# A change to a kernel

A Trainium2 kernel in Tile for eight cores. Each change is traced through the code before it is run; then its result is given, and at the end why.

## The inputs

From the reference program:

~~~python
D_MODEL = 1024
BATCH = 1
SEQ = 2048
DEPTH = 1
GRID_W = 64
NA_HEADS = 8
NA_HEAD_DIM = 64
NA_WIDTH = NA_HEADS * NA_HEAD_DIM
NA_ROWS = 8
NA_COLS = 16
RET_HEADS = 4
RET_QK_DIM = 64
RET_V_DIM = 2 * RET_QK_DIM
RET_QK_WIDTH = RET_HEADS * RET_QK_DIM
RET_V_WIDTH = RET_HEADS * RET_V_DIM
RET_CHUNK = 128
ROPE_BASE = 10000.0
MIX_WIDTH = NA_WIDTH + RET_V_WIDTH
IN_WIDTH = 3 * NA_WIDTH + 2 * RET_QK_WIDTH + 2 * RET_V_WIDTH
D_FF = 4 * D_MODEL
EPS = 1e-6
NEG = -1e30
kernel_name = 'hybrid_natten_retention_encoder'
F32 = jnp.float32
_drawn_inputs = setup_float32
def setup_float32(seed: int = 0) -> dict:
    key = jax.random.key(0)
    ks = jax.random.split(key, 12)
    base_decay = -(5.0 + jnp.arange(RET_HEADS, dtype=F32)) * float(np.log(2.0))
    x = jax.random.normal(ks[0], (BATCH, SEQ, D_MODEL), F32)
    w_in = jax.random.normal(ks[1], (DEPTH, D_MODEL, IN_WIDTH), F32) * D_MODEL ** -0.5
    w_out = jax.random.normal(ks[2], (DEPTH, MIX_WIDTH, D_MODEL), F32) * MIX_WIDTH ** -0.5
    na_rpb = jax.random.normal(ks[3], (DEPTH, NA_HEADS, 2 * NA_ROWS - 1, 2 * NA_COLS - 1), F32) * 0.02
    ret_decay_fwd = base_decay[None] + 0.05 * jax.random.normal(ks[4], (DEPTH, RET_HEADS), F32)
    ret_decay_bwd = base_decay[None] + 0.05 * jax.random.normal(ks[5], (DEPTH, RET_HEADS), F32)
    ret_norm_gain = 1.0 + 0.02 * jax.random.normal(ks[6], (DEPTH, RET_V_WIDTH), F32)
    norm_mix = 1.0 + 0.02 * jax.random.normal(ks[7], (DEPTH, D_MODEL), F32)
    norm_mlp = 1.0 + 0.02 * jax.random.normal(ks[8], (DEPTH, D_MODEL), F32)
    w_up = jax.random.normal(ks[9], (DEPTH, D_MODEL, D_FF), F32) * D_MODEL ** -0.5
    w_down = jax.random.normal(ks[10], (DEPTH, D_FF, D_MODEL), F32) * D_FF ** -0.5
    norm_final = 1.0 + 0.02 * jax.random.normal(ks[11], (D_MODEL,), F32)
    return {'x': x, 'w_in': w_in, 'w_out': w_out, 'na_rpb': na_rpb,
            'ret_decay_fwd': ret_decay_fwd, 'ret_decay_bwd': ret_decay_bwd,
            'ret_norm_gain': ret_norm_gain, 'norm_mix': norm_mix, 'norm_mlp': norm_mlp,
            'w_up': w_up, 'w_down': w_down, 'norm_final': norm_final}
def setup_float32(seed=0):
    import zlib
    import numpy as np
    out = dict(_drawn_inputs(seed))
    spreads = {}
    factors = {'na_rpb': 45.176,
     'ret_norm_gain': 6.505,
     'norm_mix': 3.152,
     'norm_mlp': 10.913,
     'norm_final': 7.988}
    for name, (base, spread) in spreads.items():
        noise = np.random.default_rng([zlib.crc32(name.encode()), seed]).standard_normal(out[name].shape)
        drawn = base * np.exp(spread * noise) if base else spread * noise
        out[name] = __import__('jax').numpy.asarray(drawn.astype(out[name].dtype))
    for name, factor in factors.items():
        out[name] = (out[name] * factor).astype(out[name].dtype)
    return out
def setup_inputs():
    return {k: jnp.asarray(v).astype(jnp.bfloat16) for k, v in setup_float32(0).items()}
~~~

## The kernel

This version passes the check below.

~~~python
import numpy as np
import ml_dtypes
import concourse.bass as bass
import concourse.tile as tile
from concourse import mybir
from concourse.libnrt import (PhysicalAddress, get_dma_mask_from_physical,
                               logical_to_physical_core_id)
F32 = mybir.dt.float32
BF16 = mybir.dt.bfloat16
ALU = mybir.AluOpType
ACTF = mybir.ActivationFunctionType
GROUPS = [list(range(8))]
NEG = -1e30
EPS = 1e-6
PADF, TW, HW_ = 32, 40, 672
def input_shard_spec():
    return {"x": (None, ("core_a", "core_b", "hbm"), None)}
def _row0(core, t):
    return 3 if core == 0 else 0 if core == 7 else 2 * t
def _consts():
    bf = ml_dtypes.bfloat16
    eye = np.eye(128, dtype=np.float32)
    flip = eye.reshape(4, 32, 128)[:, ::-1].reshape(128, 128)
    ident = np.concatenate([eye, flip], 1).astype(bf)
    mask = np.zeros((8, 2, 2, 2, 2, 32, 9, 40), np.float32)
    for c in range(8):
        for t in range(2):
            for hf in range(2):
                for ri in range(2):
                    rs = min(max(4 * c + 2 * t + ri - 4, 0), 24)
                    gr = 4 * c - 4 + _row0(c, t) + np.arange(9)
                    rv = (gr >= rs) & (gr < rs + 8)
                    cq = 32 * hf + np.arange(32)
                    lo = np.clip(cq - 8, 0, 48)
                    kc = 24 * hf + np.arange(40)
                    cv = (kc[None] >= lo[:, None]) & (kc[None] < lo[:, None] + 16)
                    ok = (rv[None, :, None] & cv[:, None, :])[::-1]
                    mask[c, t, hf, ri] = np.where(ok, 0.0, NEG)[None]
    mask = mask.reshape(8, 2, 2, 128, 360).transpose(0, 3, 1, 2, 4).astype(bf)
    pos = np.arange(2048, dtype=np.float64)
    inv = 1.0 / (10000.0 ** (np.arange(0, 64, 2) / 64.0))
    ang = pos[:, None] * inv[None]
    cs = np.stack([np.cos(ang), np.sin(ang)], 1)
    rope = np.stack([cs, cs * 0.125], 1).astype(np.float32)
    rope = rope.reshape(8, 2, 128, 2, 2, 32).transpose(0, 2, 1, 3, 4, 5).reshape(8, 128, 256)
    i = np.arange(128)
    ri_ = np.maximum(i[None, :] - i[:, None], 0)
    rj_ = np.maximum(i[:, None] - i[None, :], 0)
    cols = np.zeros((128, 16), np.float32)
    cols[:, 0], cols[:, 1] = i + 1, 128 - i
    cols[:, 2], cols[:, 3] = 127 - i, i
    f = i < 64
    cols[:, 4] = np.where(f, 128, 0)
    cols[:, 5] = np.where(f, 0, 128)
    cols[:, 6] = f
    cols[:, 7] = ~f
    cols[:, 8] = -0.5
    cols[:, 9], cols[:, 10] = 255 - i, 128 + i
    cst = np.concatenate([ri_, rj_, cols], 1).astype(np.float32)
    em = np.zeros((8, 128, 2, 8), np.float32)
    for c in range(8):
        for s in range(8):
            if s < c:
                em[c, :64, 0, s] = 256 * (c - 1 - s)
                em[c, :64, 1, s] = 1
            if s > c:
                em[c, 64:, 0, s] = 256 * (s - c - 1)
                em[c, 64:, 1, s] = 1
    percore = np.concatenate([rope, em.reshape(8, 128, 16)], 2).astype(np.float32)
    return ident, mask, cst, percore
def _chip_info(cache, arm):
    rank = arm.logical % 8
    key = (arm.node_id_4, arm.logical - rank)
    if key not in cache:
        pas = [PhysicalAddress.from_phys(logical_to_physical_core_id(key[1] + r, arm.node_id_4), node_id=arm.node_id_4)
               for r in range(8)]
        mask = 0xFFFF
        for a in pas:
            for b in pas:
                mask &= get_dma_mask_from_physical(a.phys, b.phys)
        cache[key] = (pas, mask)
    pas, mask = cache[key]
    assert pas[rank] == arm.pa
    return rank, pas, mask
NENG = 8
def kernel(tc, ins, outs):
    nc = tc.nc
    x, w_in, w_out, w_up, w_down = ins["x"], ins["w_in"], ins["w_out"], ins["w_up"], ins["w_down"]
    out = outs[0]
    ident_np, mask_np, cst_np, percore_np = _consts()
    ident_d = nc.inline_tensor(ident_np, name="identc")
    mask_d = nc.inline_tensor(mask_np, name="maskc")
    cst_d = nc.inline_tensor(cst_np, name="cstc")
    percore_d = nc.inline_tensor(percore_np, name="percorec")
    pid = nc.partition_id()
    first, last = (8 - pid) >> 3, (pid + 1) >> 3
    row0 = (first * 3, first + 2 - last * 2)
    POOL = mybir.EngineType.Pool
    cache = {}
    from contextlib import ExitStack
    with ExitStack() as es:
        cp = es.enter_context(tc.tile_pool(name="cp", bufs=1))
        wp = es.enter_context(tc.tile_pool(name="wp", bufs=7))
        psA = es.enter_context(tc.tile_pool(name="psA", bufs=4, space=bass.MemoryType.PSUM))
        psB = es.enter_context(tc.tile_pool(name="psB", bufs=2, space=bass.MemoryType.PSUM))
        psC = es.enter_context(tc.tile_pool(name="psC", bufs=2, space=bass.MemoryType.PSUM))
        dp = es.enter_context(tc.tile_pool(name="dp", bufs=1, space=bass.MemoryType.DRAM))
        es.enter_context(tc.manual_schedule(engines={POOL, mybir.EngineType.SP}))
        ees = es.enter_context(ExitStack())
        ep = ees.enter_context(tc.tile_pool(name="ep", bufs=1))
        wk = ees.enter_context(tc.tile_pool(name="wk", bufs=2))
        wk3 = ees.enter_context(tc.tile_pool(name="wk3", bufs=4))
        KEEP = {"gmf", "ident", "gmix", "xt", "fing", "junk", "mT", "epst", "xs", "hT", "diag"}
        def T(shape, dt, name):
            return (cp if name in KEEP else ep).tile(shape, dt, name=name)
        def PS(pool, tag, cols=512, dt=F32):
            return pool.tile([128, cols], dt, name=tag, tag=tag)
        head = ExitStack()
        head.enter_context(tc.manual_schedule())
        nc.scalar.preload_act_table_set("natural_log_exp_and_others")
        xt = T([128, 2, 1024], BF16, "xt")
        xv = x[0].rearrange("(t p) d -> p t d", p=128)
        nc.sync.dma_start(out=xt[:, 0, :], in_=xv[:, 0, :])
        nc.scalar.dma_start(out=xt[:, 1, :], in_=xv[:, 1, :])
        wv = w_in[0].rearrange("(k p) n -> p k n", p=128)
        def wtile():
            return wp.tile([128, 8, 512], BF16, name="wch", tag="wch")
        identt = T([128, 256], BF16, "ident")
        nc.sync.dma_start(out=identt[:], in_=ident_d[:])
        ident, flip = identt[:, 0:128], identt[:, 128:256]
        gmix = T([128, 16], BF16, "gmix")
        gmf = T([128, 8], F32, "gmf")
        nc.scalar.dma_start(out=gmix[:, 0:8], in_=ins["norm_mix"][0].rearrange("(k p) -> p k", p=128))
        w_g = {}
        for g in (1, 3, 2, 0, 4, 5):
            w_g[g] = wtile()
        for hh in range(2):
            nc.sync.dma_start(out=w_g[1][:, :, hh * 256:(hh + 1) * 256], in_=wv[:, :, 512 + hh * 256:512 + (hh + 1) * 256])
        epst = T([128, 1], F32, "epst")
        rps = T([8, HW_], BF16, "rps")
        nc.vector.memset(rps[:], 0.0)
        nc.vector.memset(epst[:], EPS)
        nc.gpsimd.dma_start(
            out=rps[:, PADF:PADF + 600].rearrange("h (r c) -> h r c", c=TW)[:, :, 0:31],
            in_=ins["na_rpb"][0])
        kwin = T([128, 12, 4, 64], BF16, "kwin")
        vw = [T([120, 2, 3, 520], BF16, f"vw{t}") for t in range(2)]
        sall = T([128, 8, 512], BF16, "sall")
        ces = ExitStack()
        cc = ces.enter_context(tc.collective(replica_groups=GROUPS, shared_outs=[kwin[:], vw[0][:], vw[1][:], sall[:]], sems=4))
        ksem, vsem, vsem1, ssem = cc.sems
        cst = T([128, 272], F32, "cst")
        nc.gpsimd.dma_start(out=cst[:], in_=cst_d[:])
        rpd = dp.tile([8, HW_], BF16, name="rpd")
        nc.gpsimd.dma_start(out=rpd[:], in_=rps[:])
        brw = [T([128, 4, 368], BF16, f"brw{t}") for t in range(2)]
        def load_brw(t):
            first_row = row0[t] + (3 - 2 * t)
            for ri in range(2):
                for par in range(2):
                    base = rpd[par:par + 1, bass.ds((first_row - ri) * TW + (PADF + 15 - 8 - 31), 8)]
                    src = bass.AP(tensor=base.tensor, offset=base.offset, ap=[[1, 32], [2 * HW_, 4], [1, 368]])
                    p0 = ri * 64 + par * 32
                    nc.sync.dma_start(out=brw[t][p0:p0 + 32, :, :], in_=src)
        for g in (3, 2):
            nc.gpsimd.memset(w_g[g][:, 0, 0:1], 0.0)
            nc.sync.dma_start(out=w_g[g][:], in_=wv[:, :, g * 512:(g + 1) * 512])
            if g == 3:
                load_brw(0)
        z12 = T([128, 12], BF16, "z12")
        nc.gpsimd.dma_start(out=z12[:, 0:4], in_=ins["ret_decay_fwd"][0:1, :].broadcast_to([128, 4]))
        nc.gpsimd.dma_start(out=z12[:, 4:8], in_=ins["ret_decay_bwd"][0:1, :].broadcast_to([128, 4]))
        pcs = T([128, 272], F32, "pcs")
        nc.gpsimd.dma_start(out=pcs[:], in_=percore_d[bass.ds(pid, 1), :, :].rearrange("o p f -> (o p) f"))
        mT = T([128, 8, 256], BF16, "mT")
        vt = T([128, 2, 8, 65], BF16, "vt")
        nc.gpsimd.memset(vt[:], 1.0)
        qz = T([128, 4, 2, 4, 2, 32], BF16, "qz")
        nc.gpsimd.memset(qz[:], 0.0)
        kvm = T([128, 2, 512], BF16, "kvm")
        qpad = T([128, 2, 2, 2, 128], BF16, "qpad")
        mask = T([128, 2, 2, 360], BF16, "mask")
        nc.gpsimd.dma_start(out=mask[:], in_=mask_d[bass.ds(pid, 1), :, :, :, :].rearrange("o p t h f -> (o p) t h f"))
        bias = T([128, 4, 4, 360], BF16, "bias")
        hT = T([128, 8, 256], BF16, "hT")
        ss = T([128, 2], F32, "ss")
        rstd = T([128, 2], F32, "rstd")
        xs = T([128, 2, 1024], BF16, "xs")
        junk = T([128, 1024], BF16, "junk")
        def transpose_1024(src, dst, t, goff, split=False):
            for h2 in range(2):
                pt = PS(psC, "pt", 1024, BF16)
                for k in range(4):
                    c0 = (4 * h2 + k) * 128
                    nc.tensor.transpose(pt[:, k * 128:(k + 1) * 128], src[:, c0:c0 + 128], ident[:])
                if split and h2 == 1:
                    for k in range(4):
                        nc.scalar.activation(out=dst[:, 4 + k, t * 128:(t + 1) * 128], in_=pt[:, k * 128:(k + 1) * 128], func=ACTF.Copy,
                                             scale=gmf[:, 4 + k:5 + k])
                    continue
                ks = slice(4 * h2, 4 * h2 + 4)
                nc.vector.tensor_tensor(out=dst[:, ks, t * 128:(t + 1) * 128], in0=pt[:, 0:512].rearrange("p (k c) -> p k c", k=4),
                                        in1=gmix[:, goff + 4 * h2:goff + 4 * h2 + 4].unsqueeze(2).broadcast_to([128, 4, 128]), op=ALU.mult)
        for t in range(2):
            nc.scalar.activation(out=junk[:], in_=xt[:, t, :], func=ACTF.Square, accum_out=ss[:, t:t + 1])
            nc.scalar.activation(out=rstd[:, t:t + 1], in_=ss[:, t:t + 1], func=ACTF.Ln, scale=1.0 / 1024, bias=epst[:])
            nc.scalar.activation(out=rstd[:, t:t + 1], in_=rstd[:, t:t + 1], func=ACTF.Exp, scale=-0.5)
            nc.vector.tensor_scalar(out=xs[:, t, :], in0=xt[:, t, :], scalar1=rstd[:, t:t + 1], scalar2=None, op0=ALU.mult)
        nc.vector.tensor_copy(out=gmf[:], in_=gmix[:, 0:8])
        for t in range(2):
            transpose_1024(xs[:, t, :], hT, t, 0, split=True)
        lg = T([128, 12], F32, "lg")
        nc.vector.tensor_copy(out=z12[0:64, 8:12], in_=z12[0:64, 0:4])
        nc.vector.tensor_copy(out=z12[64:128, 8:12], in_=z12[64:128, 4:8])
        nc.scalar.activation(out=lg[:], in_=z12[:], func=ACTF.Exp)
        nc.scalar.activation(out=lg[:], in_=lg[:], func=ACTF.Ln, scale=-1.0, bias=1.0)
        xz = T([128, 3, 4, 2], F32, "xz")
        for j, c in enumerate((256, 257, 265, 259, 258, 266)):
            nc.vector.tensor_scalar(out=xz[:, j // 2, :, j % 2], in0=lg[:, 4 * (j % 2):4 * (j % 2) + 4], scalar1=cst[:, c:c + 1],
                                    scalar2=None, op0=ALU.mult)
        a01 = T([128, 2, 4], F32, "a01")
        for j in range(2):
            nc.vector.tensor_scalar(out=a01[:, j, :], in0=lg[:, 8:12], scalar1=cst[:, 260 + j:261 + j], scalar2=None, op0=ALU.mult)
        nc.scalar.activation(out=xz[:], in_=xz[:], func=ACTF.Exp)
        nc.scalar.activation(out=a01[:], in_=a01[:], func=ACTF.Exp)
        dmat = T([128, 4, 128], F32, "dmat")
        raw = T([128, 2, 2, 4, 2, 32], F32, "raw")
        dtmp = raw[:, 0].rearrange("p q h c d -> p (q h c d)").rearrange("p (h e) -> p h e", h=4)
        for dst, c0, l0 in ((dmat[:], 0, 0), (dtmp, 128, 4)):
            nc.gpsimd.tensor_tensor(out=dst, in0=cst[:, c0:c0 + 128].unsqueeze(1).broadcast_to([128, 4, 128]),
                                    in1=lg[:, l0:l0 + 4].unsqueeze(2).broadcast_to([128, 4, 128]), op=ALU.mult)
        nc.gpsimd.tensor_tensor(out=dmat[:], in0=dmat[:], in1=dtmp, op=ALU.add)
        wst = T([128, 4, 8], F32, "wst")
        nc.vector.tensor_tensor(out=wst[:], in0=pcs[:, 256:264].unsqueeze(1).broadcast_to([128, 4, 8]),
                                in1=lg[:, 8:12].unsqueeze(2).broadcast_to([128, 4, 8]), op=ALU.mult)
        qkr = T([128, 2, 2, 4, 64], BF16, "qkr")
        qx = T([128, 2, 4, 2, 64], BF16, "qx")
        kz = T([128, 2, 4, 2, 64], BF16, "kz")
        rope = pcs[:, 0:256].rearrange("p (t q c d) -> p t q c d", t=2, q=2, c=2)
        kzb = T([128, 2, 4, 64], BF16, "kzb")
        def rope_part(eng, kind, dst):
            m = T([128, 4, 2, 4, 32], F32, f"ropem{kind}")
            cosb = rope[:, :, kind, 0, :].unsqueeze(2).broadcast_to([128, 2, 4, 32])
            sinb = rope[:, :, kind, 1, :].unsqueeze(2).broadcast_to([128, 2, 4, 32])
            x1, x2 = raw[:, :, kind, :, 0, :], raw[:, :, kind, :, 1, :]
            eng.tensor_tensor(out=m[:, 0], in0=x1, in1=cosb, op=ALU.mult)
            eng.tensor_tensor(out=m[:, 1], in0=x2, in1=sinb, op=ALU.mult)
            yield 0
            eng.tensor_tensor(out=m[:, 2], in0=x1, in1=sinb, op=ALU.mult)
            eng.tensor_tensor(out=m[:, 3], in0=x2, in1=cosb, op=ALU.mult)
            yield 0
            qv = qkr[:, kind].rearrange("p t h (c d) -> p t h c d", c=2)
            eng.tensor_tensor(out=qv[:, :, :, 0, :], in0=m[:, 0], in1=m[:, 1], op=ALU.subtract)
            eng.tensor_tensor(out=qv[:, :, :, 1, :], in0=m[:, 2], in1=m[:, 3], op=ALU.add)
            yield 0
            for t in range(2):
                eng.tensor_tensor(
                    out=dst[:, t], in0=qkr[:, kind, t].unsqueeze(2).broadcast_to([128, 4, 2, 64]),
                    in1=xz[:, kind * (1 + t)].unsqueeze(3).broadcast_to([128, 4, 2, 64]), op=ALU.mult)
                if kind == 1:
                    eng.tensor_tensor(out=kzb[:, t], in0=qkr[:, 1, t], in1=xz[:, 2 - t, :, t].unsqueeze(2).broadcast_to([128, 4, 64]), op=ALU.mult)
                yield 0
        def featmajor(g, f2):
            pa = PS(psA, "pa")
            for fi in range(2):
                f = f2 * 2 + fi
                for k in range(8):
                    nc.tensor.matmul(pa[:, fi * 256:(fi + 1) * 256], lhsT=w_g[g][:, k, f * 128:(f + 1) * 128], rhs=hT[:, k, :],
                                     start=(k == 0), stop=(k == 7))
            return pa
        def tokmajor(g, t):
            pa = PS(psA, "pa")
            for k in range(8):
                nc.tensor.matmul(pa[:], lhsT=hT[:, k, t * 128:(t + 1) * 128], rhs=w_g[g][:, k, :], start=(k == 0), stop=(k == 7))
            return pa
        kown = T([128, 4, 4, 64], BF16, "kown")
        for f2 in range(2):
            pav = featmajor(1, f2)[:].rearrange("p (a r c) -> p a r c", a=2, r=4)
            nc.scalar.copy(out=kown[:, :, f2 * 2:f2 * 2 + 2, :].rearrange("p r a c -> p a r c"), in_=pav)
            nc.vector.tensor_copy(out=kwin[:, 4:8, f2 * 2:f2 * 2 + 2, :].rearrange("p r a c -> p a r c"), in_=pav)
        for arm in tc.SwitchCoreId([POOL], n=512):
            rank, pas, msk = _chip_info(cache, arm)
            to = ((8, pas[(rank - 1) % 8]), (0, pas[(rank + 1) % 8]))
            assert bin(msk).count("1") == NENG
            cc.remote_dma_fused([bass.RemoteDMATransfer(
                dma_engine_mask=msk, srcs=[kown[:]],
                dsts=[bass.Dst(kwin[:, r:r + 4], rid=p.rid, pnc=p.pnc, write_sem=ksem.sem) for r, p in to])])
        nc.gpsimd.memset(w_g[0][:, 0, 0:1], 0.0)
        nc.sync.dma_start(out=w_g[0][:], in_=wv[:, :, 0:512])
        load_brw(1)
        nc.sync.dma_start(out=w_g[4][:], in_=wv[:, :, 4 * 512:5 * 512])
        nc.scalar.activation(out=wst[:], in_=wst[:], func=ACTF.Exp)
        nc.vector.tensor_tensor(out=wst[:], in0=wst[:], in1=pcs[:, 264:272].unsqueeze(1).broadcast_to([128, 4, 8]), op=ALU.mult)
        diag = T([128, 32, 128], BF16, "diag")
        def mkdiag(lo, hi):
            nc.gpsimd.tensor_tensor(out=diag[:, lo:hi], in0=ident.unsqueeze(1).broadcast_to([128, hi - lo, 128]),
                                    in1=wst[:].rearrange("p h s -> p (h s)")[:, lo:hi].unsqueeze(2).broadcast_to([128, hi - lo, 128]), op=ALU.mult)
        nc.gpsimd.memset(qpad[:], 0.0)
        nc.gpsimd.memset(kvm[:], 0.0)
        mkdiag(0, 32)
        for t in range(2):
            pa = tokmajor(3, t)
            nc.scalar.copy(out=raw[:, t].rearrange("p q h c d -> p (q h c d)"), in_=pa[:])
        nc.scalar.activation(out=dmat[:], in_=dmat[:], func=ACTF.Exp)
        for _ in rope_part(nc.vector, 1, kz):
            pass
        for t in range(2):
            pa = tokmajor(2, t)
            nc.scalar.copy(out=vt[:, t, :, 0:64], in_=pa[:].rearrange("p (h d) -> p h d", h=8))
        for arm in tc.SwitchCoreId([POOL], n=512):
            rank, pas, msk = _chip_info(cache, arm)
            for t, sem in ((0, vsem), (1, vsem1)):
                pieces = []
                for lr in range(4):
                    for hf in range(2):
                        src = vt[(lr % 2) * 64 + 24 * hf:(lr % 2) * 64 + 24 * hf + 40, lr // 2].rearrange("p h d -> p (h d)")
                        dsts = []
                        for dd in (-1, 0, 1):
                            to = (rank + dd) % 8
                            k = 4 + lr - 4 * dd - _row0(to, t)
                            if 0 <= k < 9:
                                dsts.append(bass.Dst(vw[t][(k % 3) * 40:(k % 3) * 40 + 40, hf, k // 3, :], rid=pas[to].rid, pnc=pas[to].pnc, write_sem=sem.sem))
                        if dsts:
                            pieces.append(([bass.Src(src)], dsts))
                cc.remote_dma_fused([bass.RemoteDMATransfer(dma_engine_mask=msk, pieces=pieces)])
        def add_bias(eng, u):
            t, hf = divmod(u, 2)
            eng.tensor_tensor(out=bias[:, u], in0=brw[t][:, :, 8 - 8 * hf:368 - 8 * hf],
                              in1=mask[:, t, hf].unsqueeze(1).broadcast_to([128, 4, 360]), op=ALU.add)
        nc.gpsimd.memset(w_g[5][:, 0, 0:1], 0.0)
        nc.sync.dma_start(out=w_g[5][:], in_=wv[:, :, 5 * 512:6 * 512])
        cc.wait_inc(ksem, 2 * NENG, acquire=[kwin[:, 0:4], kwin[:, 8:12]])
        cc.wait_inc(vsem, 3 * NENG, acquire=[vw[0][:]])
        cc.wait_inc(vsem1, 3 * NENG, acquire=[vw[1][:]])
        for _ in rope_part(nc.gpsimd, 0, qx):
            pass
        retg = T([128, 512], BF16, "retg")
        nc.gpsimd.dma_start(out=retg[:], in_=ins["ret_norm_gain"][0:1, :].broadcast_to([128, 512]))
        fing = T([128, 1024], BF16, "fing")
        nc.gpsimd.dma_start(out=gmix[:, 8:16], in_=ins["norm_mlp"][0].rearrange("(k p) -> p k", p=128))
        nc.gpsimd.dma_start(out=fing[:], in_=ins["norm_final"][:].unsqueeze(0).broadcast_to([128, 1024]))
        add_bias(nc.vector, 0)
        add_bias(nc.vector, 1)
        for f2 in range(2):
            pa = featmajor(0, f2)
            for par in range(2):
                for fi in range(2):
                    s = slice(par * 64, par * 64 + 64)
                    o = qz[s, f2 * 2 + fi, :, :, par, :]
                    i_ = pa[s, fi * 256:(fi + 1) * 256].rearrange("p (r h c) -> p h r c", r=4, h=2)[:, :, :, ::-1]
                    nc.scalar.activation(out=o, in_=i_, func=ACTF.Copy, scale=0.125)
        def tokmajor_steps(g, t):
            pa = PS(psA, "pa")
            for k in range(8):
                nc.tensor.matmul(pa[:], lhsT=hT[:, k, t * 128:(t + 1) * 128], rhs=w_g[g][:, k, :], start=(k == 0), stop=(k == 7))
                if k % 2 == 1 and k < 7:
                    yield 520
            return pa
        def s_copy(dst, pa):
            nc.scalar.copy(out=dst, in_=pa[:])
            yield
        rv = T([128, 2, 512], BF16, "rv")
        def f_rv(t):
            pa = yield from tokmajor_steps(4, t)
            side.append(s_copy(rv[:, t, :], pa))
            yield 520
        ssend = T([128, 4, 128], BF16, "ssend")
        wo = []
        wov = w_out[0].rearrange("(k p) n -> p k n", p=128)
        def f_states():
            pk, pc = PS(psA, "pa"), PS(psA, "pa")
            for h in range(4):
                hs = slice(h * 128, (h + 1) * 128)
                for t in range(2):
                    nc.tensor.matmul(pk[:, hs], lhsT=kz[:, t, h].rearrange("p d e -> p (d e)"), rhs=rv[:, t, hs], start=(t == 0), stop=(t == 1))
            for t in range(2):
                for h in range(4):
                    hs = slice(h * 128, (h + 1) * 128)
                    nc.tensor.matmul(pc[t * 64:t * 64 + 64, hs], lhsT=kzb[:, t, h], rhs=rv[:, t, hs], start=True, stop=True)
            side.append(s_ssend(pk, pc))
            yield 1000
        def s_ssend(pk, pc):
            nc.scalar.copy(out=ssend[:].rearrange("p h e -> p (h e)"), in_=pk[:])
            nc.scalar.copy(out=kvm[0:64, 1, :], in_=pc[0:64, :])
            nc.vector.tensor_copy(out=kvm[64:128, 0, :], in_=pc[64:128, :])
            i1 = cc.remote_dma_broadcast_einops(sall[:], ssend[:].rearrange("p h e -> p (h e)"), remote_sem=ssem, repeat="R p f -> S p R f")
            for g in range(2):
                wt = wtile()
                nc.gpsimd.memset(wt[:, 0, 0:1], 0.0)
                nc.sync.dma_start(out=wt[:], in_=wov[:, :, g * 512:(g + 1) * 512])
                wo.append(wt)
            cc.wait_inc(ssem, i1, acquire=[sall[:]])
            yield
        gate = T([128, 2, 512], BF16, "gate")
        def f_gate(t):
            pa = yield from tokmajor_steps(5, t)
            side.append(s_gate(t, pa))
            yield 520
        def s_gate(t, pa):
            th = wk.tile([128, 512], F32, name="th")
            rg = wk.tile([128, 512], BF16, name="rg")
            sg = wk.tile([128, 512], BF16, name="sg")
            nc.scalar.activation(out=th[:], in_=pa[:], func=ACTF.Exp, scale=-1.0)
            nc.vector.tensor_tensor(out=rg[:], in0=pa[:], in1=retg[:], op=ALU.mult)
            yield
            nc.vector.tensor_scalar(out=th[:], in0=th[:], scalar1=1e18, scalar2=None, op0=ALU.min)
            yield
            nc.scalar.activation(out=th[:], in_=th[:], func=ACTF.Ln, bias=1.0)
            nc.scalar.activation(out=sg[:], in_=th[:], func=ACTF.Exp, scale=-1.0)
            nc.gpsimd.tensor_tensor(out=gate[:, t, :], in0=rg[:], in1=sg[:], op=ALU.mult)
            yield
        kTr = T([128, 2, 2, 128], BF16, "kTr")
        qxT = T([128, 2, 4, 128], BF16, "qxT")
        qxa = T([128, 2, 4, 128], BF16, "qxa")
        at = T([128, 2, 4, 128], BF16, "at")
        def s_intra(t):
            pt = PS(psA, "pa", 1024, BF16)
            for j in range(4):
                nc.tensor.transpose(pt[:, j * 128:(j + 1) * 128],
                                    qkr[:, j // 2, t, 2 * (j % 2):2 * (j % 2) + 2, :].rearrange("p a d -> p (a d)"), ident[:])
            yield
            ptv = pt[:, 0:256].rearrange("p (a c) -> p a c", a=2)
            for par in range(2):
                s = slice(par * 64, par * 64 + 64)
                nc.vector.tensor_copy(out=qpad[s, t, :, par, :], in_=ptv[s])
            nc.vector.tensor_copy(out=kTr[:, t].rearrange("p a c -> p (a c)"), in_=pt[:, 256:512])
            pt = PS(psA, "pa", 1024, BF16)
            for h in range(4):
                nc.tensor.transpose(pt[:, h * 128:(h + 1) * 128], qx[:, t, h].rearrange("p a d -> p (a d)"), ident[:])
            yield
            nc.scalar.copy(out=qxT[:, t].rearrange("p a c -> p (a c)"), in_=pt[:, 0:512])
            nc.gpsimd.tensor_tensor(out=qxa[:, t], in0=qxT[:, t],
                                    in1=a01[:, 1 - t, :].unsqueeze(2).broadcast_to([128, 4, 128]), op=ALU.mult)
            s_ps = PS(psA, "pa")
            for h in range(4):
                nc.tensor.matmul(s_ps[:, h * 128:(h + 1) * 128], lhsT=kTr[:, t, h // 2, :], rhs=qpad[:, t, h // 2, h % 2, :], start=True, stop=True)
            yield
            nc.vector.tensor_tensor(out=at[:, t].rearrange("p a c -> p (a c)"), in0=s_ps[:], in1=dmat[:].rearrange("p a c -> p (a c)"), op=ALU.mult)
            yield
        stx = T([128, 512], BF16, "stx")
        def f_combine():
            pst = PS(psA, "pa")
            for h in range(4):
                hs = slice(h * 128, (h + 1) * 128)
                for s in range(8):
                    nc.tensor.matmul(pst[:, hs], lhsT=diag[:, h * 8 + s, :], rhs=sall[:, s, hs], start=(s == 0), stop=(s == 7))
                yield 600
            side.append(s_stx(pst))
        def s_stx(pst):
            nc.scalar.copy(out=stx[:, 0:256], in_=pst[:, 0:256])
            nc.vector.tensor_copy(out=stx[:, 256:512], in_=pst[:, 256:512])
            yield
        mixr = T([128, 2, 512], BF16, "mixr")
        def s_retout(t):
            po = PS(psA, "pa")
            for h in range(4):
                hs = slice(h * 128, (h + 1) * 128)
                nc.tensor.matmul(po[:, hs], lhsT=at[:, t, h, :], rhs=rv[:, t, hs], start=True, stop=False)
                nc.tensor.matmul(po[:, hs], lhsT=qxT[:, t, h, :], rhs=kvm[:, t, hs], start=False, stop=False)
                nc.tensor.matmul(po[:, hs], lhsT=qxa[:, t, h, :], rhs=stx[:, hs], start=False, stop=True)
            yield
            bs = wk.tile([128, 4, 6], F32, name="bs")
            ba = wk.tile([128, 4, 2], F32, name="ba")
            for h in range(4):
                nc.vector.bn_stats(out=bs[:, h, :], in_=po[:, h * 128:(h + 1) * 128])
            for h in range(4):
                nc.vector.bn_aggr(out=ba[:, h, :], in_=bs[:, h, :])
            rst = wk.tile([128, 4], F32, name="rst")
            nc.scalar.activation(out=rst[:], in_=ba[:, :, 1], func=ACTF.Ln, bias=epst[:])
            nc.scalar.activation(out=rst[:], in_=rst[:], func=ACTF.Exp, scale=-0.5)
            nmu = wk.tile([128, 4], F32, name="nmu")
            nc.vector.scalar_tensor_tensor(out=nmu[:], in0=ba[:, :, 0], scalar=-1.0, in1=rst[:], op0=ALU.mult, op1=ALU.mult)
            yr = wk.tile([128, 512], BF16, name="yr")
            for h in range(4):
                hs = slice(h * 128, (h + 1) * 128)
                if h < 2:
                    nc.vector.tensor_scalar(out=yr[:, hs], in0=po[:, hs], scalar1=ba[:, h, 0:1], scalar2=rst[:, h:h + 1], op0=ALU.subtract, op1=ALU.mult)
                else:
                    nc.scalar.activation(out=yr[:, hs], in_=po[:, hs], func=ACTF.Identity, scale=rst[:, h:h + 1], bias=nmu[:, h:h + 1])
            nc.vector.tensor_tensor(out=mixr[:, t, :], in0=yr[:], in1=gate[:, t, :], op=ALU.mult)
            yield
            yield
            pt = PS(psC, "pt", 1024, BF16)
            for j in range(4):
                nc.tensor.transpose(pt[:, j * 128:(j + 1) * 128], mixr[:, t, j * 128:(j + 1) * 128], ident[:])
            yield
            if t == 0:
                nc.vector.tensor_copy(out=mT[:, 4:8, t * 128:(t + 1) * 128], in_=pt[:, 0:512].rearrange("p (j c) -> p j c", j=4))
            else:
                nc.scalar.copy(out=mT[:, 4:8, t * 128:(t + 1) * 128], in_=pt[:, 0:512].rearrange("p (j c) -> p j c", j=4))
            yield
        side = []
        ro = [s_retout(t) for t in range(2)]
        def finish(*gens):
            for g in gens:
                for _ in g:
                    pass
        def all_fillers():
            yield from f_rv(0)
            yield WAIT
            yield from f_rv(1)
            yield WAIT
            yield from f_states()
            i0, i1 = s_intra(0), s_intra(1)
            side.append(i0)
            side.append(i1)
            yield WAIT
            yield from f_gate(0)
            yield WAIT
            finish(i0, i1)
            yield from f_combine()
            yield WAIT
            side.append(ro[0])
            g1 = f_gate(1)
            yield next(g1)
            yield next(g1)
            yield WAIT
            yield from g1
            yield WAIT
            side.append(ro[1])
            yield WAIT
            load_wu(5)
            outproj(0, 0)
            yield WAIT
            outproj(0, 1)
            yield WAIT
        mixn = T([128, 4, 256], BF16, "mixn")
        rrec = T([128, 4, 4], F32, "rrec")
        S, P, PV, PT, PE_ = {}, {}, {}, {}, {}
        def na_scores(i):
            u, pr = divmod(i, 4)
            t, hf = divmod(u, 2)
            S[i] = PS(psB, "ps", 360)
            nc.tensor.matmul(S[i][:].rearrange("p (r c) -> p r c", r=9),
                             lhsT=qz[:, pr, hf, 2 * t:2 * t + 2].rearrange("p r a c -> p (r a c)"),
                             rhs=kwin[:, bass.ds(row0[t], 9), pr, 24 * hf:24 * hf + 40], start=True, stop=True)
        def na_softmax(i):
            sn = wk.tile([128, 360], F32, name="sn")
            nm = wk.tile([128, 1], F32, name="nm")
            nc.vector.tensor_tensor_reduce(out=sn[:], in0=S[i][:], in1=bias[:, i // 4, i % 4, :], scale=-1.0, scalar=3e38,
                                           op0=ALU.add, op1=ALU.min, accum_out=nm[:])
            P[i] = wk3.tile([128, 360], BF16, name="p")
            nc.scalar.activation(out=P[i][:], in_=sn[:], func=ACTF.Exp, scale=-1.0, bias=nm[:])
        def na_transpose(j):
            PT[j] = PS(psC, "pt", 1024, BF16)
            for a in range(2):
                for b in range(3):
                    c0 = a * 384 + b * 128
                    nc.tensor.transpose(PT[j][0:120, c0:c0 + 128], P[2 * j + a][:, b * 120:(b + 1) * 120], ident[:])
        def na_evac(j):
            PE_[j] = wk3.tile([120, 2, 12, 32], BF16, name="pT")
            i_ = PT[j][0:120, 0:768].rearrange("p (e a c) -> p a e c", a=2, e=12)
            if j % 2 == 0:
                nc.vector.tensor_copy(out=PE_[j][:], in_=i_)
            else:
                nc.scalar.copy(out=PE_[j][:], in_=i_)
        def na_pv(i):
            u, pr = divmod(i, 4)
            t, hf = divmod(u, 2)
            if pr == 0:
                PV[0] = PS(psA, "pa")
            for b in range(3):
                for par in range(2):
                    h = 2 * pr + par
                    nc.tensor.matmul(PV[0][par * 64:par * 64 + 64, pr * 65:(pr + 1) * 65],
                                     lhsT=PE_[i // 2][:, par, (i % 2) * 6 + 2 * b:(i % 2) * 6 + 2 * b + 2, :].rearrange("p e c -> p (e c)"),
                                     rhs=vw[t][:, hf, b, h * 65:(h + 1) * 65], start=(b == 0), stop=(b == 2))
            if pr == 3:
                pvv = PV[0][:, 0:260].rearrange("p (h d) -> p h d", h=4)
                rr = rrec[:, u, :]
                nc.vector.reciprocal(out=rr, in_=pvv[:, :, 64])
                nc.vector.tensor_tensor(out=mixn[:, u].rearrange("p (h d) -> p h d", h=4), in0=pvv[:, :, 0:64],
                                        in1=rr.unsqueeze(2).broadcast_to([128, 4, 64]), op=ALU.mult)
        def na_mT(u):
            t, hf = divmod(u, 2)
            pt = PS(psC, "pt", 1024, BF16)
            for pr in range(4):
                for par in range(2):
                    s = slice(par * 64, par * 64 + 64)
                    nc.tensor.transpose(pt[s, pr * 64:(pr + 1) * 64], mixn[s, u, pr * 64:(pr + 1) * 64], flip[s, s])
            nc.scalar.copy(out=mT[:, 0:4, t * 128:(t + 1) * 128].rearrange("p j (r h c) -> p j r h c", r=2, h=2)[:, :, :, hf, :],
                           in_=pt[:, 0:256].rearrange("p (j r c) -> p j r c", j=4, r=2))
        WAIT = 1e6
        work = all_fillers()
        def sides():
            for g in list(side):
                if next(g, "end") == "end":
                    side.remove(g)
        def fill(q):
            got = 0
            while got < q:
                cost = next(work, None)
                if cost is None:
                    return
                got += cost
        wuv = w_up[0].rearrange("(k p) n -> p k n", p=128)
        wu = []
        def load_wu(n):
            for g in range(len(wu), n):
                wt = wtile()
                nc.sync.dma_start(out=wt[:], in_=wuv[:, :, g * 512:(g + 1) * 512])
                wu.append(wt)
        x1, h2T = xs, hT
        def outproj(t, g):
            pa = PS(psA, "pa")
            for k in (4, 5, 6, 7, 0, 1, 2, 3):
                nc.tensor.matmul(pa[:], lhsT=mT[:, k, t * 128:(t + 1) * 128], rhs=wo[g][:, k, :], start=(k == 4), stop=(k == 3))
            nc.vector.tensor_tensor(out=x1[:, t, g * 512:(g + 1) * 512], in0=pa[:], in1=xt[:, t, g * 512:(g + 1) * 512], op=ALU.add)
        uA = diag[:].rearrange("p (f a) c -> p f (a c)", a=2)
        uB = []
        def ut(f):
            return uA[:, f] if f < 16 else uB[0][:, f - 16]
        def up_half(c, t):
            pu = PS(psB, "ps", 512)
            for fi in range(4):
                for k in range(8):
                    nc.tensor.matmul(pu[:, fi * 128:(fi + 1) * 128], lhsT=wu[c][:, k, fi * 128:(fi + 1) * 128],
                                     rhs=h2T[:, k, t * 128:(t + 1) * 128], start=(k == 0), stop=(k == 7))
            ur = wk.tile([128, 512], BF16, name="rg")
            nc.scalar.activation(out=ur[:], in_=pu[:], func=ACTF.Relu)
            nc.vector.tensor_tensor(out=uA[:, 4 * c:4 * c + 4, t * 128:(t + 1) * 128], in0=ur[:].rearrange("p (f c) -> p f c", f=4),
                                    in1=ur[:].rearrange("p (f c) -> p f c", f=4), op=ALU.mult)
        head.close()
        loop = ExitStack()
        loop.enter_context(tc.manual_schedule(engines={POOL, mybir.EngineType.SP, mybir.EngineType.PE}))
        for j in range(10):
            if j < 8:
                na_scores(2 * j)
                na_scores(2 * j + 1)
            if j >= 2:
                na_evac(j - 2)
            if j < 8:
                na_softmax(2 * j)
                na_softmax(2 * j + 1)
            if j in (1, 3):
                add_bias(nc.vector, 2 + j // 2)
            sides()
            if 1 <= j < 9:
                na_transpose(j - 1)
            if j >= 2:
                na_pv(2 * j - 4)
                na_pv(2 * j - 3)
            fill(1e6)
            sides()
            if j in (4, 6, 8):
                na_mT(j // 2 - 2)
        fill(1e9)
        finish(*ro)
        na_mT(3)
        outproj(1, 0)
        transpose_1024(x1[:, 0, :], h2T, 0, 8)
        outproj(1, 1)
        for c in range(3):
            up_half(c, 0)
        side.clear()
        ces.close()
        loop.close()
        ees.close()
        ep = es.enter_context(tc.tile_pool(name="lp", bufs=1, reuse_waits="tile"))
        wk = es.enter_context(tc.tile_pool(name="lwk", bufs=2, reuse_waits="tile"))
        ss2 = T([128, 2], F32, "ss2")
        r2 = T([128, 2], F32, "r2")
        uB.append(T([128, 16, 256], BF16, "uB"))
        ybuf = dp.tile([2, 2, 8, 128, 512], BF16, name="ybuf")
        def stats2(t):
            nc.scalar.activation(out=junk[:], in_=x1[:, t, :], func=ACTF.Square, accum_out=ss2[:, t:t + 1])
            nc.vector.tensor_scalar(out=r2[:, t:t + 1], in0=ss2[:, t:t + 1], scalar1=1.0 / 1024, scalar2=EPS, op0=ALU.mult, op1=ALU.add)
            nc.vector.reciprocal(out=r2[:, t:t + 1], in_=r2[:, t:t + 1])
        load_wu(8)
        wdv = w_down[0].rearrange("(g k p) n -> g p k n", p=128, k=4)
        wd = []
        for g in range(8):
            wt = ep.tile([128, 4, 1024], BF16, name=f"wd{g}")
            nc.sync.dma_start(out=wt[:], in_=wdv[g])
            wd.append(wt)
        transpose_1024(x1[:, 1, :], h2T, 1, 8)
        for c in range(3):
            up_half(c, 1)
        for f2 in range(6, 16):
            pu = PS(psB, "ps", 512)
            for fi in range(2):
                f = f2 * 2 + fi
                for k in range(8):
                    nc.tensor.matmul(pu[:, fi * 256:(fi + 1) * 256], lhsT=wu[f // 4][:, k, (f % 4) * 128:(f % 4 + 1) * 128],
                                     rhs=h2T[:, k, :], start=(k == 0), stop=(k == 7))
            ur = wk.tile([128, 512], BF16, name="ur")
            nc.scalar.activation(out=ur[:], in_=pu[:], func=ACTF.Relu)
            dst = uA[:, f2 * 2:f2 * 2 + 2] if f2 < 8 else uB[0][:, f2 * 2 - 16:f2 * 2 - 14]
            nc.vector.tensor_tensor(out=dst.rearrange("p a c -> p (a c)"), in0=ur[:], in1=ur[:], op=ALU.mult)
            if f2 in (7, 8):
                stats2(f2 - 7)
        x2 = T([128, 2, 1024], F32, "x2")
        y = T([128, 2, 2, 512], BF16, "y")
        ss3 = T([128, 2, 2], F32, "ss3")
        rs3 = T([128, 2], F32, "rs3")
        ovg = [out[0].rearrange("(r t p) d -> t r p d", t=2, p=128)[:, :, :, g * 512:(g + 1) * 512] for g in range(2)]
        with tc.collective(replica_groups=GROUPS, shared_outs=[ybuf[:]], sems=6) as cc:
            for t in range(2):
                for g in range(2):
                    gs = slice(g * 512, (g + 1) * 512)
                    pa = PS(psA, "pa")
                    for k in range(32):
                        nc.tensor.matmul(pa[:], lhsT=ut(k)[:, t * 128:(t + 1) * 128], rhs=wd[k // 4][:, k % 4, gs],
                                         start=(k == 0), stop=(k == 31))
                    nc.vector.scalar_tensor_tensor(out=x2[:, t, gs], in0=pa[:], scalar=r2[:, t:t + 1],
                                                   in1=x1[:, t, gs], op0=ALU.mult, op1=ALU.add)
                    nc.scalar.activation(out=junk[:, gs], in_=x2[:, t, gs], func=ACTF.Square, accum_out=ss3[:, t, g:g + 1])
                nc.vector.tensor_tensor(out=rs3[:, t:t + 1], in0=ss3[:, t, 0:1], in1=ss3[:, t, 1:2], op=ALU.add)
                nc.scalar.activation(out=rs3[:, t:t + 1], in_=rs3[:, t:t + 1], func=ACTF.Ln, scale=1.0 / 1024, bias=epst[:])
                nc.scalar.activation(out=rs3[:, t:t + 1], in_=rs3[:, t:t + 1], func=ACTF.Exp, scale=-0.5)
                for g in range(2):
                    gs = slice(g * 512, (g + 1) * 512)
                    nc.vector.scalar_tensor_tensor(out=y[:, t, g], in0=x2[:, t, gs], scalar=rs3[:, t:t + 1], in1=fing[:, gs], op0=ALU.mult, op1=ALU.mult)
                parts = [(g, p0, p0 + 64) for g in range(2) for p0 in (0, 64)] if t else [(g, 0, 128) for g in range(2)]
                sm = cc.sems[2 * t:2 * t + len(parts)]
                for arm in tc.SwitchCoreId([POOL], n=512):
                    rank, pas, msk = _chip_info(cache, arm)
                    for j, (g, p0, p1) in enumerate(parts):
                        cc.remote_dma(ybuf[t, g, rank, p0:p1], y[p0:p1, t, g], remote_sem=sm[j], pid=pas[0].pnc, routing_id=pas[0].rid, dma_engine_mask=msk)
                    if rank == 0:
                        for j, (g, p0, p1) in enumerate(parts):
                            cc.wait_inc(sm[j], 8 * NENG, acquire=[ybuf[t, g, :, p0:p1]])
                with tc.If(pid == 0):
                    for g, p0, p1 in parts:
                        nc.sync.dma_start(out=ovg[g][t, :, p0:p1], in_=ybuf[t, g, :, p0:p1])
~~~

## The check

Each version is built for the chip and then run in the instruction-level simulator with its race detector on. The run must end, and the outputs must be finite and agree with the reference within bounds. A version can fail by a data race, a semaphore race, a deadlock, NaN or inf, wrong values, a read of memory that it has not written, or a refusal by the build. The simulator fills memory that was never written with NaN and refuses most reads of bytes that still belong to an earlier tile. Tile gives a tile its slot at its first write; tiles of one tag take their slots in the order in which the code first writes them, while other ready work may be reordered; a deadlock over slots is found when the kernel is built. The race detector takes semaphore waits and drains, with what follows from them, as order. Queue order serves between TensorE's matmuls and transposes, except in the row-tile case below; on another engine it does not order a compute instruction's write after an earlier compute instruction's read, whatever the distance. It also counts as data races, when nothing orders them, two engines on one PSUM bank and 32-partition quadrant, reads included; two matmuls from different row tiles of one tiling mode into one bank and quadrant; and two Pool instructions in which different Q7 cores both read or both write the same 16 partitions, the cores being counted from each operand's start partition. A wait on an engine's compute instruction covers its earlier compute instructions. Most reads of SBUF or PSUM bytes last written under another tensor's name are refused, padding included.

## Change 1, to the kernel above

~~~diff
--- before.py
+++ after.py
@@ -402,7 +402,6 @@
             sg = wk.tile([128, 512], BF16, name="sg")
             nc.scalar.activation(out=th[:], in_=pa[:], func=ACTF.Exp, scale=-1.0)
             nc.vector.tensor_tensor(out=rg[:], in0=pa[:], in1=retg[:], op=ALU.mult)
-            yield
             nc.vector.tensor_scalar(out=th[:], in0=th[:], scalar1=1e18, scalar2=None, op0=ALU.min)
             yield
             nc.scalar.activation(out=th[:], in_=th[:], func=ACTF.Ln, bias=1.0)
@@ -477,8 +476,8 @@
                     nc.vector.tensor_scalar(out=yr[:, hs], in0=po[:, hs], scalar1=ba[:, h, 0:1], scalar2=rst[:, h:h + 1], op0=ALU.subtract, op1=ALU.mult)
                 else:
                     nc.scalar.activation(out=yr[:, hs], in_=po[:, hs], func=ACTF.Identity, scale=rst[:, h:h + 1], bias=nmu[:, h:h + 1])
+            yield
             nc.vector.tensor_tensor(out=mixr[:, t, :], in0=yr[:], in1=gate[:, t, :], op=ALU.mult)
-            yield
             yield
             pt = PS(psC, "pt", 1024, BF16)
             for j in range(4):
@@ -505,19 +504,22 @@
             side.append(i0)
             side.append(i1)
             yield WAIT
-            yield from f_gate(0)
-            yield WAIT
+            g0 = f_gate(0)
+            yield next(g0)
+            yield next(g0)
             finish(i0, i1)
             yield from f_combine()
             yield WAIT
             side.append(ro[0])
+            yield from g0
+            yield WAIT
             g1 = f_gate(1)
             yield next(g1)
             yield next(g1)
-            yield WAIT
+            yield next(g1)
+            yield WAIT
+            side.append(ro[1])
             yield from g1
-            yield WAIT
-            side.append(ro[1])
             yield WAIT
             load_wu(5)
             outproj(0, 0)
@@ -634,12 +636,12 @@
                 na_softmax(2 * j + 1)
             if j in (1, 3):
                 add_bias(nc.vector, 2 + j // 2)
-            sides()
             if 1 <= j < 9:
                 na_transpose(j - 1)
             if j >= 2:
                 na_pv(2 * j - 4)
                 na_pv(2 * j - 3)
+            sides()
             fill(1e6)
             sides()
             if j in (4, 6, 8):
~~~

### Trace

1. The diff, hunk by hunk.
 - `s_gate`: one `yield` goes, so the `min` on `th` joins the first step.
 - `s_retout`: one `yield` moves from after the `mixr` write to before it; buffers `yr`, `gate`, `mixr`.
 - `all_fillers`: `f_gate(0)` is split as `g0`, with `finish(i0, i1)` and `f_combine` between its halves (tag `pa`, 4 banks); `ro[0]` precedes the rest of `g0`; `g1` runs three parts before WAIT; `ro[1]` is appended before its rest.
 - Main loop: the first `sides()` moves after `na_pv`.

2. Generator counts. `tokmajor_steps` yields at k=1, 3, 5, then `f_gate` yields once more: four values. Two `next(g0)` issue k=0..3 and three `next(g1)` issue k=0..5, so no StopIteration leaks. Costs of 520, 600 and 1000 stay far below 1e6, so each `fill(1e6)` up to j=8 stops only at WAIT.

3. Early trips. j=0: fill does `f_rv(0)`, then its copy. j=1: `f_rv(1)`, then its copy. j=2: `f_states`, then sides run `s_ssend` and step 1 of `i0`, `i1`. j=3: the first sides run step 2 of both. The fill issues `g0` k=0..3, finishes both intra generators, and runs `f_combine`; the last sides drop the ended generators and run `s_stx`. `sall` was acquired by `cc.wait_inc(ssem, i1, acquire=[sall[:]])` at j=2, traced before the combine matmuls. `diag` and `rv` are older. Closed.

4. Is `gate[:, 0]` read before it is written, now that `ro[0]` stands ahead of `s_gate(0)` in `side`? j=4: the fill appends `ro[0]`, issues k=4..7, and appends `s_gate(0)`. Last sides: `ro[0]` step 1 (`po`), gate step 1 (Exp, `rg`, min). j=5 first sides: `ro[0]` step 2 ends at the new `yield` after `yr`; then gate step 2 writes `gate[:, 0]`. j=5 last sides: `ro[0]` step 3 reads it in `mixr`. The moved `yield` is exactly what puts the write first.

5. The same for t=1. j=5 fill: `g1` k=0..5. j=6 fill: append `ro[1]`, k=6, 7, append `s_gate(1)`. j=6 last sides: `ro[1]` step 1, gate step 1. j=7 first sides: `ro[1]` step 2, gate step 2 writes `gate[:, 1]`. j=7 last sides: `mixr[:, 1]`. Write before read again.

6. Other inputs of `s_retout(0)` at j=4: `at`, `qxT`, `qxa` come from the finished intra steps at j=3, `stx` from the last sides of j=3, `kvm` from `s_ssend` at j=2. All are traced earlier.

7. Can the half-open `g0` bank starve tag `pa`, with PE in program order? PE allocations: PV(u=0), pk, pc, a0, a1 at j=2; b0, b1, G0, c0, c1, pst at j=3; PV(u=1), po0 at j=4. Only G0 needs later PE work at c0, c1 and pst. The b tiles are read by the `qxT` copies, the c tiles by the `at` multiply with `dmat`, pst by `s_stx`; none of these readers needs a later PE instruction. At po0 the held ones are PV(u=1) and G0, the latter complete by then. At j=6 G1 and PV(u=2) are held while po1 comes after G1 is complete. At most two of four banks are held open, so no cycle.

8. Accumulation across the split: G0 uses `start=(k == 0)` and the interleaved matmuls go to other tiles. The Trainium skill's PSUM page says a first matmul clears bits in its own 2 KiB bank only; a live `pa` owns its bank. The partial sum survives.

9. Tag `pt`, 2 banks. At j=6: PT[5], then the `ro[0]` transposes, then `na_mT(1)`. PT[5]'s reader `na_evac(5)` is traced at j=7 but depends only on PT[5] and on a `pT` slot whose `na_pv` is past. `ro[0]`'s copy is traced before `na_mT(1)`. Either bank can come free; the same holds at j=8 with `ro[1]`.

10. `outproj(0, 0)` at j=7 reads `mT[:, :, 0:128]`. Blocks 4..7 come from `ro[0]` step 5 at j=6; blocks 0..3 from `na_mT(0)` at j=4 and `na_mT(1)` at the end of j=6. All are written first. `outproj(0, 1)` follows at j=8. `ro[1]` writes its half at j=8 and `na_mT(2)`, `na_mT(3)` precede `outproj(1, 0)`.

11. Tag `wch`, 7 slots: `wo` takes two and `load_wu(5)` five, so `w_g[5]` must be released. Its last matmul is at j=6, `load_wu(5)` at j=7. Pool still sends `ssend` before its `ssem` wait, and the combine comes after local states, so the cores do not wait in a ring.

12. The merged `min` follows Exp on the same `th`, a dependency Tile tracks. No operand, shape or space changes.

13. No fault was found. The riskiest access is the `mixr` read of `gate[:, t]`, closed by the `yield` placed before it; next is the open G0 bank, closed by the count in step 7. The forecast is a pass.

Verdict before the run: it passes the check (chance of passing: 93 in 100).

### Result

The version passed the check.

## Why change 1 passed

A near version read memory that it had not written, or went out of bounds:

~~~text
concourse.bass_interp.WorkerFailure: Worker process crashed during simulation: 1 (exit code 1), 2 (exit code 1), 3 (exit code 1), 4 (exit code 1), 5 (exit code 1), 6 (exit code 1), 7 (exit code 1)
Worker 1 raised RuntimeError: Attempt to read data for sbuf tensor gate_1968 (id: 57) accessed memory that's uninitialized
(The other workers' errors are in this exception's `raised`, and on stderr.)
~~~

From that version to this one:

~~~diff
--- before.py
+++ after.py
@@ -403,5 +403,4 @@
             nc.scalar.activation(out=th[:], in_=pa[:], func=ACTF.Exp, scale=-1.0)
             nc.vector.tensor_tensor(out=rg[:], in0=pa[:], in1=retg[:], op=ALU.mult)
-            yield
             nc.vector.tensor_scalar(out=th[:], in0=th[:], scalar1=1e18, scalar2=None, op0=ALU.min)
             yield
@@ -478,6 +477,6 @@
                 else:
                     nc.scalar.activation(out=yr[:, hs], in_=po[:, hs], func=ACTF.Identity, scale=rst[:, h:h + 1], bias=nmu[:, h:h + 1])
+            yield
             nc.vector.tensor_tensor(out=mixr[:, t, :], in0=yr[:], in1=gate[:, t, :], op=ALU.mult)
-            yield
             yield
             pt = PS(psC, "pt", 1024, BF16)
~~~

The weak place is `gate[:, t, :]`, written by `s_gate(t)` and read by the `mixr` multiply of `s_retout(t)`. `all_fillers` now appends `ro[0]` and `ro[1]` to `side` ahead of their `s_gate`, so in each `sides()` pass the reader is advanced first. Tile takes dependencies from the order in which the code issues accesses, so a read issued before any write has no producer to wait for.

In this version the second advance of `ro[t]` stops at the `yield` placed before the `mixr` line. In that same pass `s_gate(t)` takes its second step and writes `gate[:, t, :]`; the multiply is issued one pass later.

The near version lacks that `yield` and has one more in `s_gate`. There `ro[0]` issues `mixr` in its second advance, in the first `sides()` of j=5. `s_gate(0)` then only reaches its second part; its gate write comes a pass later, in the last `sides()` of j=5. The message names the tensor: "Attempt to read data for sbuf tensor gate_1968", uninitialized. Either differing hunk alone would still leave the read first by this count (not run). The deciding rule, program order as dependency order, comes from the code and the message.

On a chip. No chip run of this version is shown, and a pass in the simulator leaves that open.

The trace in hindsight. Step 4 decided it: it follows `ro[0]` and `s_gate(0)` pass by pass and puts the gate write in the first `sides()` of j=5 and the read in the last. Step 5 gives the same for j=7. Recounted, the pass counts of both hold. Step 4's last sentence and step 13 credit the moved `yield` alone; by the count above, the `yield` dropped from `s_gate` is needed as well.

Step 7's "At most two of four banks are held open" holds for banks that still need PE work: PV(u=1) joins G0 at j=4, and PV(u=2) joins G1 at j=6. More banks can be allocated with a read still pending: at j=3 G0, c0 and c1 can all be live when pst comes. Of these only G0 needs later PE work; the readers of c0 and c1 need none, so the step's point stands.

Step 11 is wrong to give Pool a wait on `ssem`. This `cc.wait_inc` only declares the count and holds no engine; the later reads of `sall`, the combine matmuls, wait for it. The send still does not depend on that wait, so the absence of a ring stands.

The pass settles the slot doubts of steps 7, 9 and 11 for the build.

To carry over. When generators that issue instructions are advanced from one list in turn, and the consumer is moved ahead of the producer in that list, count the yields of each up to the shared buffer and check that the write is issued in an earlier turn than the read.
